# A change to a kernel

A Trainium2 kernel in Tile. Each change is traced through the code before it is run; then its result is given, and at the end why.

## The inputs

From the reference program:

~~~python
D_MODEL = 1024
BATCH = 1
SEQ = 1024
DEPTH = 1
N_META = 16
EPS = 1e-6
ATT_HEADS = 8
ATT_KV_HEADS = 2
ATT_GROUP = ATT_HEADS // ATT_KV_HEADS
HEAD_DIM = 64
WINDOW = 128
ATT_BLOCK = 128
ROPE_THETA = 10000.0
GLA_HEADS = 4
GLA_DK = 256
GLA_DV = 512
GLA_DK_HEAD = GLA_DK // GLA_HEADS
GLA_DV_HEAD = GLA_DV // GLA_HEADS
GLA_RANK = 16
GLA_TAU = 16.0
GLA_CHUNK = 16
D_FF = 2816
CONV_WIDTH = 3
ATT_Q = ATT_HEADS * HEAD_DIM
ATT_KV = ATT_KV_HEADS * HEAD_DIM
SPLIT_SIZES = (ATT_Q, ATT_KV, ATT_KV, GLA_DK, GLA_DK, GLA_DV, GLA_DV, GLA_RANK, D_MODEL, D_MODEL)
SPLIT_POINTS = tuple(int(s) for s in np.cumsum(SPLIT_SIZES)[:-1])
D_IN = int(sum(SPLIT_SIZES))
kernel_name = "hybrid_swa_sink_gla_convglu_block"
_first_inputs = setup_inputs
_narrow_inputs = setup_inputs
~~~

The reference program's inputs, by name, type and shape:

~~~text
x: float32 [1, 1024, 1024]
meta_tokens: float32 [16, 1024]
mix_norm: float32 [1, 1024]
w_in: float32 [1, 1024, 4368]
b_in: float32 [1, 4368]
w_alpha: float32 [1, 16, 256]
b_alpha: float32 [1, 256]
attn_sinks: float32 [1, 8]
gla_head_norm: float32 [1, 128]
w_proj_attn: float32 [1, 512, 1024]
w_proj_gla: float32 [1, 512, 1024]
w_out: float32 [1, 1024, 1024]
ffn_norm: float32 [1, 1024]
w_up: float32 [1, 1024, 5632]
conv_w: float32 [1, 3, 2816]
conv_b: float32 [1, 2816]
w_down: float32 [1, 2816, 1024]
final_norm: float32 [1024]
~~~

## The kernel

This version passes the check below.

~~~python
from contextlib import ExitStack
import concourse.bass as bass
import concourse.tile as tile
from concourse import mybir
from concourse.masks import make_identity
from concourse._compat import with_exitstack
F32 = mybir.dt.float32
F32R = mybir.dt.float32r
U8 = mybir.dt.uint8
I32 = mybir.dt.int32
AF = mybir.ActivationFunctionType
ALU = mybir.AluOpType
AX = mybir.AxisListType
PSUM = bass.MemoryType.PSUM
P = 128
D = 1024
KT = D // P
T = 1040
NM = 16
QS = 14
NQ = T - QS
NFF = 22
FF = 2816
EPS = 1e-6
NEG = -1.0e30
DECAY_MAX = 64.0
LAG = 1
SPAN = 33
ATT = (1, 0, 2, 3, 4, 5, 6, 7, 8)
CF = 512
POOL_X = (2, 4, 6, 8)
AQ, AK, AV, GQ, GK, GV, GR, GL, GA, GB = 0, 512, 640, 768, 1024, 1280, 1792, 2304, 2320, 3344
TILES = [(0, NM)] + [(NM + P * i, P) for i in range(8)]
CH_ALL = [(0, 272), (272, 384), (656, 384)]
CH_Q = [(14, 258), (272, 384), (656, 384)]
CH_E = [(14, 342), (356, 342), (698, 342)]
CH_V = [(16, 340), (356, 342), (698, 342)]
LEVELS = (64, 32, 16, 8, 4, 2)
@with_exitstack
def hybrid_block(ctx, tc, x, meta, mix_norm, w_in, b_in, w_alpha, b_alpha, sinks, ghn,
                 w_pa, w_pg, w_out, ffn_norm, w_up, conv_w, conv_b, w_down, fnorm,
                 rope_c, rope_s, masks, out):
    nc = tc.nc
    pe, act, dve, pool, sp = nc.tensor, nc.scalar, nc.vector, nc.gpsimd, nc.sync
    x = x[0]
    w_in, w_up, w_down, w_out = w_in[0], w_up[0], w_down[0], w_out[0]
    w_pa, w_pg, w_alpha = w_pa[0], w_pg[0], w_alpha[0]
    out = out[0]
    def f32(ap):
        return ap.bitcast(F32)
    cp = ctx.enter_context(tc.tile_pool(name="cp", bufs=1))
    big = ctx.enter_context(tc.tile_pool(name="big", bufs=1))
    wp = ctx.enter_context(tc.tile_pool(name="wp", bufs=2))
    dp = ctx.enter_context(tc.tile_pool(name="dp", bufs=1, space=bass.MemoryType.DRAM))
    ps = ctx.enter_context(tc.tile_pool(name="ps", bufs=1, space=PSUM))
    PB = {"mm": 3, "s": 2, "pt": 1, "pv": 2}
    def bank(tag, name):
        return ps.tile([P, 512], F32, tag=tag, bufs=PB[tag], name=name)
    def split(st, hi, lo):
        act.copy(hi, st)
        dve.tensor_tensor(lo, st, f32(hi), ALU.subtract)
    def strip(parts, nk, name):
        st = wp.tile([P, KT, P], F32, tag="wst", name=f"st_{name}")
        hi = wp.tile([P, KT, P], F32R, tag="whi", name=f"hi_{name}")
        lo = wp.tile([P, KT, P], F32R, tag="wlo", name=f"lo_{name}")
        for d, s in parts(st):
            sp.dma_start(d, s)
        split(st[:, :nk], hi[:, :nk], lo[:, :nk])
        return hi, lo
    def cols(w, c0, nk):
        return lambda st: [(st[:, :nk], w[:, c0:c0 + P].rearrange("(k p) n -> p k n", p=P))]
    def dense(wt, rh, rl, nk, n, name):
        hi, lo = wt
        o = bank("mm", f"d_{name}")
        for k in range(nk):
            pe.matmul(o[:, :n], hi[:, k, :], rh(k), start=(k == 0), stop=False)
            pe.matmul(o[:, :n], hi[:, k, :], rl(k), start=False, stop=False)
            pe.matmul(o[:, :n], lo[:, k, :], rh(k), start=False, stop=(k == nk - 1))
        return o
    def rsqrt_act(dst, ms, tmp):
        act.activation(tmp, ms, AF.Sqrt, bias=eps_c[:ms.shape[0]], scale=1.0)
        dve.reciprocal(dst, tmp)
    def rsqrt_newton(y, x, t, ti):
        dve.tensor_scalar(x, x, EPS, None, ALU.add)
        dve.tensor_scalar(ti, x.bitcast(I32), 1, None, ALU.logical_shift_right)
        dve.tensor_scalar(y.bitcast(I32), ti, -1.0, 1597463007.0, ALU.mult, ALU.add)
        for _ in range(3):
            dve.tensor_tensor(t, y, y, ALU.mult)
            dve.scalar_tensor_tensor(t, t, -0.5, x, ALU.mult, ALU.mult)
            dve.scalar_tensor_tensor(y, t, 1.5, y, ALU.add, ALU.mult)
    eps_c = cp.tile([P, 1], F32, name="eps_c")
    pool.memset(eps_c, EPS)
    warm = cp.tile([P, 1], F32, name="warm")
    act.activation(warm, eps_c, AF.Sqrt)
    ident = cp.tile([P, P], F32, name="ident")
    make_identity(nc, ident)
    uh = big.tile([P, KT, T], F32R, tag="A", name="uh")
    ul = big.tile([P, KT, T], F32R, tag="B", name="ul")
    xs = [big.tile([P, 4, D], F32, tag=t, name=f"xs{t}") for t in ("C1", "C2")]
    keep = tc.alloc_tile_pool(name="keep", bufs=1)
    ks_ = [[keep.tile([P, T], F32R, name=f"ks{kv}{z}") for z in range(2)] for kv in range(2)]
    vs_ = [keep.tile([P, 10, P], F32R, name=f"vs{kv}") for kv in range(2)]
    gq = keep.tile([P, 2, T], F32, name="gq")
    gk = keep.tile([P, 2, T], F32, name="gk")
    ebl = keep.tile([P, 9, 2], F32, name="ebl")
    at0 = keep.tile([NM, 4, NM], F32, name="at0")
    y0 = keep.tile([P, 4, 2], F32, name="y0")
    gate_d = dp.tile([20 * P, NQ], F32, name="gate_d")
    gv_d = dp.tile([T, 512], F32, name="gv_d")
    early = tc.alloc_tile_pool(name="early", bufs=1)
    gbc = early.tile([P, D], F32, name="gbc")
    crow = early.tile([P, P], F32, name="crow")
    ccol = cp.tile([P, P], F32, name="ccol")
    bcol = ccol[:, 0:32]
    fcol = ccol[:, 32:40]
    cwb = ccol[:, 40:128].rearrange("p (t f) -> p t f", t=4)
    def const_load():
        rows = [(0, 4, 0, b_in[0, AQ:AQ + 256].rearrange("(j p) -> j p", p=64)),
                (0, 4, 64, b_in[0, AQ + 256:AQ + 512].rearrange("(j p) -> j p", p=64)),
                (4, 5, 0, b_in[0, AK:AK + P].rearrange("(j p) -> j p", p=P)),
                (5, 9, 0, b_in[0, GQ:GQ + 512].rearrange("(j p) -> j p", p=P)),
                (9, 13, 0, b_in[0, GR:GR + 512].rearrange("(j p) -> j p", p=P)),
                (13, 29, 0, b_in[0, GA:GA + 2048].rearrange("(j p) -> j p", p=P)),
                (29, 31, 0, b_alpha[0].rearrange("(j p) -> j p", p=P)),
                (31, 32, 0, ghn[0].rearrange("(j p) -> j p", p=P)),
                (32, 40, 0, ffn_norm[0].rearrange("(j p) -> j p", p=P)),
                (40, 106, 0, conv_w[0].rearrange("t (f p) -> (t f) p", p=P)),
                (106, 128, 0, conv_b[0].rearrange("(f p) -> f p", p=P))]
        for a, b, c, v in rows:
            sp.dma_start(crow[a:b, c:c + v.shape[1]], v)
    def const_turn():
        tp = bank("pt", "ctp")
        pe.transpose(tp[:, :P], crow, ident)
        dve.tensor_copy(ccol, tp[:, :P])
    mkf = cp.tile([P, P], F32, name="mkf")
    mkn = cp.tile([P, P], F32, name="mkn")
    mkt = early.tile([P, P], F32, name="mkt")
    mk = cp.tile([P, P], U8, name="mk")
    mu = cp.tile([P, P], U8, name="mu")
    m0f = early.tile([2, NM], F32, name="m0f")
    m0 = cp.tile([2, NM], U8, name="m0")
    ones_m = cp.tile([P, P], F32, name="ones_m")
    ones_r = cp.tile([P, 1], F32, name="ones_r")
    def mask_make():
        pool.memset(ones_m, 1.0 / D)
        pool.memset(ones_r, 1.0)
        for t, sh, cm, st, base in ((mkf, [P, P], -1, 1, 0), (mkt, [P, P], 1, -1, 0), (m0f, [2, NM], 1, -1, QS)):
            pool.memset(t, 1.0)
            pool.affine_select(out=t, in_=t, compare_op=ALU.is_ge, fill=0.0, base=base,
                               pattern=[[st, sh[1]]], channel_multiplier=cm)
        pool.tensor_scalar(mkn, mkf, -1.0, 1.0, ALU.mult, ALU.add)
        pool.tensor_copy(mk, mkt)
        pool.tensor_copy(mu, mkf)
        pool.tensor_copy(m0, m0f)
    def x_load(i):
        t0, n = TILES[i]
        sp.dma_start(xs[(i % 8) // 4][:n, i % 4], meta if i == 0 else x[t0 - NM:t0 - NM + n])
    junk = early.tile([P, D], F32, name="junk")
    def x_norm(i):
        t0, n = TILES[i]
        xt = xs[(i % 8) // 4][:n, i % 4]
        ss = early.tile([P, 3], F32, tag="ss", bufs=4, name=f"ss{i}")
        act.activation(junk[:n], xt, AF.Square, scale=1.0 / 32.0, accum_out=ss[:n, 0:1])
        rsqrt_act(ss[:n, 2:3], ss[:n, 0:1], ss[:n, 1:2])
        if i in POOL_X:
            pool.tensor_tensor(xt, xt, gbc[:n], ALU.mult)
            dve.tensor_scalar(xt, xt, ss[:n, 2:3], None, ALU.mult)
        else:
            dve.scalar_tensor_tensor(xt, xt, ss[:n, 2:3], gbc[:n], ALU.mult, ALU.mult)
    def x_turn(i):
        t0, n = TILES[i]
        xt = xs[(i % 8) // 4][:n, i % 4]
        for h in range(2):
            tp = bank("s" if h else "pv", f"tp{i}_{h}")
            for k in range(4):
                pe.transpose(tp[:, k * P:k * P + n], xt[:, (h * 4 + k) * P:(h * 4 + k + 1) * P],
                             ident[:n, :n])
            tv = tp.rearrange("p (k n) -> p k n", k=4)[:, :, :n]
            hv = uh[:, h * 4:h * 4 + 4, t0:t0 + n]
            act.copy(hv, tv)
            dve.tensor_tensor(ul[:, h * 4:h * 4 + 4, t0:t0 + n], tv, f32(hv), ALU.subtract)
    def ur(t, c0, n):
        return lambda k: t[:, k, c0:c0 + n]
    def qparts(j):
        def f(st):
            return [(st[:, :, hf * 64:hf * 64 + 64],
                     w_in[:, AQ + (j + 4 * hf) * 64:AQ + (j + 4 * hf) * 64 + 64].rearrange(
                         "(k p) n -> p k n", p=P)) for hf in range(2)]
        return f
    def pparts(i):
        def f(st):
            return [(st[hf * 64:hf * 64 + 64, 0:4],
                     w_pa[hf * 256:hf * 256 + 256, i * P:i * P + P].rearrange("(j p) n -> p j n", p=64))
                    for hf in range(2)] + \
                   [(st[:, 4:8], w_pg[:, i * P:i * P + P].rearrange("(k p) n -> p k n", p=P))]
        return f
    def gplan(a, b):
        return [(f"g{g}", cols(w_in, (GR + g * P) if g < 4 else (GA + (g - 4) * P), KT), KT) for g in range(a, b)]
    plan = [("q4", cols(w_in, AK, KT), KT)] + [(f"q{j}", qparts(j), KT) for j in range(4)]
    plan += [(f"gk{s}", cols(w_in, GK + s * P, KT), KT) for s in range(2)]
    plan += gplan(0, 4)
    plan += [(f"gq{s}", cols(w_in, GQ + s * P, KT), KT) for s in range(2)]
    plan += gplan(4, 20)
    plan += [(f"p{i}", pparts(i), KT) for i in range(KT)]
    for z in range(2):
        plan += [(f"wo{i}_{z}", cols(w_out, i * P, KT), KT) for i in range(KT)]
    for f in range(NFF):
        plan += [(f"ua{f}", cols(w_up, f * P, KT), KT), (f"uv{f}", cols(w_up, FF + f * P, KT), KT)]
    ready = []
    def fetch(m=2):
        while len(ready) < m and plan:
            nm, parts, nk = plan.pop(0)
            ready.append((nm, strip(parts, nk, nm)))
    def take(name):
        fetch(1 if name == "q4" else 2)
        nm, wt = ready.pop(0)
        assert nm == name, (nm, name)
        return wt
    def run(name, chunks, consume, between=lambda c0: None):
        wt = take(name)
        for c0, n in chunks:
            between(c0)
            consume(dense(wt, ur(uh, c0, n), ur(ul, c0, n), KT, n, f"{name}_{c0}"), c0, n)
    mask_make()
    x_load(0)
    x_load(1)
    act.dma_start(gbc, mix_norm[0].partition_broadcast(P))
    x_load(2)
    x_norm(0)
    x_norm(1)
    for i in (3, 4):
        x_load(i)
    x_norm(2)
    x_turn(0)
    fetch(1)
    x_load(5)
    const_load()
    x_norm(3)
    x_turn(1)
    x_norm(4)
    x_turn(2)
    for i in (6, 7, 8):
        x_load(i)
    cs = early.tile([P, T], F32, name="cs")
    sn = early.tile([P, T], F32, name="sn")
    c1 = None
    def x_more(c0):
        if c0 == 0:
            const_turn()
            x_norm(5)
            x_turn(3)
        elif c0 == 272:
            x_norm(6)
            x_turn(4)
            x_norm(7)
            x_turn(5)
            fetch(1)
        else:
            x_norm(8)
            for i in (6, 7, 8):
                x_turn(i)
            for b in range(4):
                act.dma_start(cs[b * 32:b * 32 + 32], rope_c)
                act.dma_start(sn[b * 32:b * 32 + 32], rope_s[(b % 2) * 32:(b % 2) * 32 + 32])
    for j in (4, 0, 1, 2, 3):
        isk = j == 4
        o0 = 0 if isk else QS
        rt = early.tile([P, T], F32, tag="rt", bufs=2, name=f"rt{j}")
        rs = early.tile([P, T], F32, tag="rs", bufs=1, name=f"rs{j}")
        run(f"q{j}", CH_ALL if isk else CH_Q,
            lambda o, c0, n: act.activation(rt[:, c0:c0 + n], o[:, :n], AF.Identity,
                                            bias=bcol[:, j:j + 1], scale=1.0),
            x_more if isk else lambda c0: None)
        if isk:
            c1 = big.tile([P, 4, NQ], F32, tag="C1", name="c1")
        for b in range(4):
            act.dma_start(rs[b * 32:b * 32 + 32, o0:], rt[(b ^ 1) * 32:(b ^ 1) * 32 + 32, o0:])
        pool.tensor_tensor(rs[:, o0:], rs[:, o0:], sn[:, o0:], ALU.mult)
        dve.tensor_tensor(rt[:, o0:], rt[:, o0:], cs[:, o0:], ALU.mult)
        if isk:
            dve.tensor_tensor(rt, rt, rs, ALU.add)
            for kv in range(2):
                r, ro = slice(kv * 64, kv * 64 + 64), slice(64 - kv * 64, P - kv * 64)
                kh, kl = ks_[kv]
                act.copy(kh[r], rt[r])
                dve.tensor_tensor(kl[r], rt[r], f32(kh[r]), ALU.subtract)
                act.copy(kh[ro], rt[r])
                pool.tensor_copy(kl[ro], f32(kl[r]))
        else:
            dve.tensor_tensor(c1[:, j, :], rt[:, o0:], rs[:, o0:], ALU.add)
    early.release()
    bgq8 = cp.tile([P, 2], F32, name="bgq8")
    dve.tensor_scalar(bgq8, bcol[:, 5:7], 0.125, None, ALU.mult)
    tm = tc.alloc_tile_pool(name="tm", bufs=1)
    btm = tm.tile([P, 656], F32, name="btm")
    act.dma_start(btm[:, 0:P], b_in[0, AV:AV + P].partition_broadcast(P))
    act.dma_start(btm[:, P:640], b_in[0, GV:GV + 512].partition_broadcast(P))
    act.dma_start(btm[:, 640:656], b_in[0, GL:GL + 16].partition_broadcast(P))
    wal = tm.tile([NM, 256], F32, name="wal")
    act.dma_start(wal, w_alpha)
    glT = tm.tile([NM, T], F32, name="glT")
    vp = tm.tile([P, P], F32, name="vp")
    pool.memset(vp, 0.0)
    def evac_gq(dst, bias, scale, s):
        return lambda o, c0, n: act.activation(dst[:, s, c0:c0 + n], o[:, :n], AF.Identity,
                                               bias=bias, scale=scale)
    def split_v(i, n, src):
        for kv in range(2):
            sv = src[:n, kv * 64:kv * 64 + 64]
            hi = vs_[kv][:n, i, kv * 64:kv * 64 + 64]
            lo = vs_[kv][:n, i, 64 - kv * 64:P - kv * 64]
            act.copy(hi, sv)
            pool.tensor_tensor(lo, sv, f32(hi), ALU.subtract)
    def tm_weights(hf):
        th = tm.tile([P, KT, 328], F32R, tag="th", name=f"th{hf}")
        tl = tm.tile([P, KT, 328], F32R, tag="tl", name=f"tl{hf}")
        for k in range(KT):
            st = tm.tile([P, 328], F32, tag="tst", bufs=2, name=f"tst{hf}_{k}")
            r = slice(k * P, k * P + P)
            if hf == 0:
                sp.dma_start(st[:, 0:P], w_in[r, AV:AV + P])
                sp.dma_start(st[:, P:328], w_in[r, GV:GV + 200])
            else:
                sp.dma_start(st[:, 0:312], w_in[r, GV + 200:GV + 512])
                sp.dma_start(st[:, 312:328], w_in[r, GL:GL + 16])
            split(st, th[:, k, :], tl[:, k, :])
        return th, tl
    def tm_run(hf, th, tl):
        for i, (t0, n) in enumerate(TILES):
            o = bank("mm", f"tm{hf}_{i}")
            for k in range(KT):
                a, b = uh[:, k, t0:t0 + n], ul[:, k, t0:t0 + n]
                pe.matmul(o[:n, :328], a, th[:, k, :], start=(k == 0), stop=False)
                pe.matmul(o[:n, :328], a, tl[:, k, :], start=False, stop=False)
                pe.matmul(o[:n, :328], b, th[:, k, :], start=False, stop=(k == KT - 1))
            tv = tm.tile([P, 328], F32, tag="tv", bufs=2, name=f"tv{hf}_{i}")
            dve.tensor_tensor(tv[:n], o[:n, :328], btm[:n, hf * 328:hf * 328 + 328], ALU.add)
            if hf == 0:
                split_v(i, n, tv)
                sp.dma_start(gv_d[t0:t0 + n, 0:200], tv[:n, P:328])
                if i == 0:
                    act.dma_start(vp[P - NM:], tv[:NM, :P])
            else:
                sp.dma_start(gv_d[t0:t0 + n, 200:512], tv[:n, 0:312])
                gp = bank("s", f"gp{i}")
                pe.transpose(gp[:NM, :n], tv[:n, 312:328], ident[:n, :n])
                act.copy(glT[:, t0:t0 + n], gp[:NM, :n])
    def gate(g, between=lambda c0: None):
        def consume(o, c0, n):
            ev = keep.tile([P, 342], F32, tag="ev", bufs=2, name=f"gev{g}_{c0}")
            act.activation(ev[:, :n], o[:, :n], AF.Silu if g < 4 else AF.Identity,
                           bias=bcol[:, 9 + g:10 + g], scale=1.0)
            sp.dma_start(gate_d[g * P:g * P + P, c0 - QS:c0 - QS + n], ev[:, :n])
        run(f"g{g}", CH_E, consume, between)
    w0 = tm_weights(0)
    run("gk0", CH_ALL, evac_gq(gk, bcol[:, 7:8], 1.0, 0))
    run("gk1", CH_ALL, evac_gq(gk, bcol[:, 8:9], 1.0, 1))
    for g in range(4):
        gate(g)
    run("gq0", CH_ALL, evac_gq(gq, bgq8[:, 0:1], 0.125, 0))
    tm_run(0, *w0)
    split_v(9, P, vp)
    w1 = tm_weights(1)
    run("gq1", CH_ALL, evac_gq(gq, bgq8[:, 1:2], 0.125, 1))
    tm_run(1, *w1)
    tb = tm.tile([P, KT * 328], F32R, tag="th", name="tb")
    tq = tm.tile([P, KT * 328], F32R, tag="tl", name="tq")
    la = f32(tb)[:, :2 * T].rearrange("p (s t) -> p s t", s=2)
    zt = f32(tq)[:, :2 * T].rearrange("p (s t) -> p s t", s=2)
    for s in range(2):
        ba = bcol[:, 29 + s:30 + s]
        for c0, n in CH_ALL:
            o = bank("s", f"z{s}_{c0}")
            pe.matmul(o[:, :n], wal[:, s * P:s * P + P], glT[:, c0:c0 + n], start=True, stop=True)
            dve.tensor_scalar(zt[:, s, c0:c0 + n], o[:, :n], ba, 0.0, ALU.add, ALU.min)
            act.activation(la[:, s, c0:c0 + n], o[:, :n], AF.Abs, bias=ba, scale=1.0)
    act.activation(la, la, AF.Exp, scale=-1.0)
    act.activation(la, la, AF.Ln, bias=1.0, scale=1.0)
    dve.tensor_tensor(la, zt, la, ALU.subtract)
    for s in range(2):
        for t0, n in TILES:
            v = la[:, s, t0:t0 + n]
            dve.tensor_tensor_scan(v, ones_r.broadcast_to([P, n]), v, 0.0, ALU.mult, ALU.add)
    def lasts(s):
        return [la[:, s, NM - 1:NM], la[:, s, NM:].rearrange("p (c n) -> p c n", n=P)[:, :, P - 1]]
    for s in range(2):
        l0, l1 = lasts(s)
        dve.tensor_copy(ebl[:, 0:1, s], l0)
        dve.tensor_copy(ebl[:, 1:9, s], l1)
    lr = tm.tile([P, 9, 2], F32, name="lr")
    dve.tensor_copy(lr, ebl)
    act.activation(ebl, ebl, AF.Exp, scale=1.0 / 16)
    at = big.tile([P, 8, 4, P], F32, tag="C2", name="at")
    pool.memset(at, 0.0)
    pool.memset(at0, 0.0)
    def grams(c, lq, lk):
        t0, n = TILES[c]
        dst = at0 if c == 0 else at[:, c - 1]
        for z in range(2):
            r = slice(z * 64, z * 64 + 64)
            o = bank("pv", f"gm{c}_{z}").rearrange("p (s m) -> p s m", s=4)
            for s in range(2):
                pe.matmul(o[:n, s, :n], lk(r, s), lq(r, s), start=True, stop=True)
            dve.copy_predicated(dst[:n, z * 2:z * 2 + 2, :], mu[:n, :n].unsqueeze(1).broadcast_to([n, 2, n]),
                                o[:n, 0:2, :n])
    def middle(c0, t0, nch, n):
        w = nch * n
        qk = f32(tq)[:, :4 * w].rearrange("p (z s t) -> p z s t", z=2, s=2)
        for s in range(2):
            bv = la[:, s, t0:t0 + w].rearrange("p (c n) -> p c n", n=n)
            dve.tensor_tensor(qk[:, 0, s].rearrange("p (c n) -> p c n", n=n), bv,
                              bv[:, :, n // 2 - 1:n // 2].broadcast_to([P, nch, n]), ALU.subtract)
        act.activation(qk[:, 1], qk[:, 0], AF.Exp, scale=-1.0 / 16)
        act.activation(qk[:, 0], qk[:, 0], AF.Exp, scale=1.0 / 16)
        dve.tensor_tensor(qk[:, 0], qk[:, 0], gq[:, :, t0:t0 + w], ALU.mult)
        pool.tensor_tensor(qk[:, 1], qk[:, 1], gk[:, :, t0:t0 + w], ALU.mult)
        for c in range(nch):
            grams(c0 + c, lambda r, s: qk[r, 0, s, c * n:c * n + n], lambda r, s: qk[r, 1, s, c * n:c * n + n])
    gate(4)
    middle(0, 0, 1, NM)
    middle(1, NM, 4, P)
    gate(5)
    fl = tm.tile([P, 2], F32, name="fl")
    fi = tm.tile([1, 1], I32, name="fi")
    dve.tensor_reduce(fl[:, 0:1], lr.rearrange("p a b -> p (a b)"), AX.X, ALU.min)
    fp_ = bank("s", "flag")
    pe.transpose(fp_[:1, :P], fl[:, 0:1], ident)
    dve.tensor_reduce(fl[:1, 1:2], fp_[:1, :P], AX.X, ALU.min)
    dve.tensor_scalar(fi, fl[:1, 1:2], -16.0 * DECAY_MAX, None, ALU.is_lt)
    middle(5, NM + 4 * P, 4, P)
    gate(6)
    def levels(c, lmk):
        t0, n = TILES[c]
        b = la[:, :, t0:t0 + n]
        qc, kc = gq[:, :, t0:t0 + n], gk[:, :, t0:t0 + n]
        dst = at0 if c == 0 else at[:, c - 1]
        pool.memset(dst[:n], 0.0)
        def gram(lhs, qsl, oview, mask_i, m):
            mm = lmk[:n, mask_i * 64:mask_i * 64 + n // 2].rearrange("p (a m) -> p a m", m=m)
            for z in range(2):
                r = slice(z * 64, z * 64 + 64)
                o = bank("s", f"lg{c}_{mask_i}_{z}").rearrange("p (j m) -> p j m", j=4)
                for s in range(2):
                    pe.matmul(o[:n, s, :n // 2], lhs[r, s, :], qsl(r, s), start=True, stop=True)
                for s in range(2):
                    dve.copy_predicated(oview(z * 2 + s), mm,
                                        o[:n, s, :n // 2].rearrange("p (a m) -> p a m", m=m))
        for li, m in enumerate(LEVELS + (1,)):
            if m >= n:
                continue
            nb_ = n // (2 * m)
            e = tm.tile([P, 2, P], F32, tag="lv", bufs=1, name=f"lv{c}_{m}")
            bv = b.rearrange("p s (a m) -> p s a m", m=2 * m)
            ev = e[:, :, :n].rearrange("p s (a m) -> p s a m", m=2 * m)
            kv_ = kc.rearrange("p s (a m) -> p s a m", m=2 * m)
            qv_ = qc.rearrange("p s (a m) -> p s a m", m=2 * m)
            hi = 2 * m if m == 1 else m
            for s in range(2):
                rf = bv[:, s, :, hi - 1:hi].broadcast_to([P, nb_, m])
                pool.tensor_tensor(ev[:, s, :, :m], rf, bv[:, s, :, :m], ALU.subtract)
                pool.tensor_tensor(ev[:, s, :, m:], bv[:, s, :, m:], rf, ALU.subtract)
            act.activation(e[:, :, :n], e[:, :, :n], AF.Exp, scale=1.0 / 16)
            for s in range(2):
                pool.tensor_tensor(ev[:, s, :, :m], ev[:, s, :, :m], kv_[:, s, :, :m], ALU.mult)
                pool.tensor_tensor(ev[:, s, :, m:], ev[:, s, :, m:], (kv_ if m == 1 else qv_)[:, s, :, m:],
                                   ALU.mult)
            view = lambda z, q: dst[:n, z, :n].rearrange("p (a m) -> p a m", m=2 * m)[:, :, q]
            if m == 1:
                gram(kc, lambda r, s: qv_[r, s, :, 0:1], lambda z: view(z, slice(0, 1)), 6, 1)
                gram(e[:, :, :n], lambda r, s: qv_[r, s, :, 1:2], lambda z: view(z, slice(1, 2)), 7, 1)
            else:
                gram(e[:, :, :n], lambda r, s: ev[r, s, :, m:], lambda z: view(z, slice(m, 2 * m)), li, m)
    flag = nc.values_load(fi[0:1, 0:1], min_val=0, max_val=1)
    with tc.If(flag > 0):
        lmk = tm.tile([P, 512], U8, tag="lmk", name="lmk")
        lmf = tm.tile([P, 512], F32, tag="tv", bufs=2, name="lmf")
        sp.dma_start(lmf, masks)
        dve.tensor_copy(lmk, lmf)
        for c in range(9):
            levels(c, lmk)
    dq = f32(tq)[:, :2 * T].rearrange("p (s t) -> p s t", s=2)
    for s in range(2):
        act.activation(dq[:, s], la[:, s], AF.Exp, scale=1.0 / 16)
        dve.tensor_tensor(la[:, s, :NM], lr[:, 0, s:s + 1].broadcast_to([P, NM]), la[:, s, :NM], ALU.subtract)
        lc = la[:, s, NM:].rearrange("p (c n) -> p c n", n=P)
        dve.tensor_tensor(lc, lr[:, 1:, s].unsqueeze(2).broadcast_to([P, 8, P]), lc, ALU.subtract)
    for s in range(2):
        act.activation(la[:, s], la[:, s], AF.Exp, scale=1.0 / 16)
    pool.tensor_tensor(gk[:, 0], gk[:, 0], la[:, 0], ALU.mult)
    for s in range(2):
        dve.tensor_tensor(gq[:, s], gq[:, s], dq[:, s], ALU.mult)
    dve.tensor_tensor(gk[:, 1], gk[:, 1], la[:, 1], ALU.mult)
    tm.release()
    mix = tc.alloc_tile_pool(name="mix", bufs=1)
    snk = mix.tile([P, 8], F32, name="snk")
    snk8 = mix.tile([P, 8], F32, name="snk8")
    act.dma_start(snk, sinks[0].partition_broadcast(P))
    dve.tensor_scalar(snk8, snk, 8.0, None, ALU.mult)
    def attn(i, kv):
        t0, n = (QS, 2) if i == 0 else TILES[i]
        q0 = t0 - QS
        nk = NM if i == 0 else P
        r, ro = slice(kv * 64, kv * 64 + 64), slice(64 - kv * 64, P - kv * 64)
        kh, kl = ks_[kv]
        qs = mix.tile([P, 4, P], F32R, tag="qs", bufs=2, name=f"qs{i}_{kv}")
        qv = c1[r, :, q0:q0 + n]
        act.copy(qs[r, :, :n], qv)
        dve.tensor_tensor(qs[ro, :, :n], qv, f32(qs[r, :, :n]), ALU.subtract)
        yield
        sm = mix.tile([P, 4, P], F32, tag="sm", bufs=2, name=f"sm{i}_{kv}")
        smv = sm[:n, :, :nk]
        if i < 2:
            pool.memset(sm[:n], NEG)
        for hp in range(2):
            o = bank("s", f"s{i}_{kv}_{hp}").rearrange("p (j m) -> p j m", j=2)
            if i == 0:
                k0, k1, oc = 0, NM, 0
            elif i == 1:
                k0, k1, oc = 0, NM + P, P - NM
            else:
                k0, k1, oc = t0 - P, t0 + P, 0
            for jj in range(2):
                j = hp * 2 + jj
                ov = o[:n, jj, oc:oc + k1 - k0]
                pe.matmul(ov, qs[:, j, :n], kh[:, k0:k1], start=True, stop=False)
                pe.matmul(ov, qs[:, j, :n], kl[:, k0:k1], start=False, stop=True)
            hs = slice(hp * 2, hp * 2 + 2)
            if i == 0:
                dve.copy_predicated(sm[:n, hs, :NM], m0[:n].unsqueeze(1).broadcast_to([n, 2, NM]), o[:n, :, :NM])
            else:
                act.copy(sm[:, hs, oc:P], o[:, :, oc:P])
                dve.copy_predicated(sm[:, hs, :], mk[:, :P].unsqueeze(1).broadcast_to([P, 2, P]),
                                    o[:, :, P:2 * P])
        st4 = mix.tile([P, 8, 4], F32, tag="st4", bufs=2, name=f"st4_{i}_{kv}")
        mx, nb, sm4, es, rc = (st4[:n, z, :] for z in range(5))
        sk = slice(kv * 4, kv * 4 + 4)
        dve.tensor_reduce(mx, smv, AX.X, ALU.max)
        dve.tensor_tensor(mx, mx, snk8[:n, sk], ALU.max)
        dve.tensor_scalar(nb, mx, -0.125, None, ALU.mult)
        dve.tensor_tensor(es, snk[:n, sk], nb, ALU.add)
        for j in range(4):
            act.activation(sm[:n, j, :nk], sm[:n, j, :nk], AF.Exp, bias=nb[:, j:j + 1], scale=0.125,
                           accum_out=sm4[:, j:j + 1])
        act.activation(es, es, AF.Exp)
        dve.tensor_tensor(rc, sm4, es, ALU.add)
        dve.reciprocal(rc, rc)
        dve.tensor_tensor(smv, smv, rc.unsqueeze(2).broadcast_to([n, 4, nk]), ALU.mult)
        yield
        pt = bank("pt", f"pt{i}_{kv}")
        ptv = pt.rearrange("p (j m) -> p j m", j=4)[:nk, :, :n]
        for j in range(4):
            pe.transpose(pt[:nk, j * P:j * P + n], sm[:n, j, :nk], ident[:n, :n])
        pr = [mix.tile([P, 4, P], F32R, tag=f"pr{z}", bufs=1, name=f"pr{z}_{i}_{kv}") for z in range(4)]
        hf = mix.tile([P, 4, P], F32R, tag="hf", bufs=1, name=f"hf{i}_{kv}")
        lf = mix.tile([P, 4, P], F32, tag="lf", bufs=1, name=f"lf{i}_{kv}")
        hv, lv = hf[:nk, :, :n], lf[:nk, :, :n]
        act.copy(hv, ptv)
        if i == 0:
            lv = pr[1][:nk, :, :n]
            dve.tensor_tensor(lv, ptv, f32(hv), ALU.subtract)
            blocks = [(0, hv), (0, lv)]
        else:
            mb, mn = mkf.unsqueeze(1).broadcast_to([P, 4, P]), mkn.unsqueeze(1).broadcast_to([P, 4, P])
            dve.tensor_tensor(lv, ptv, f32(hv), ALU.subtract)
            dve.tensor_tensor(pr[0], ptv, mb, ALU.mult)
            dve.tensor_tensor(pr[1], ptv, mn, ALU.mult)
            pool.tensor_tensor(pr[2], lv, mb, ALU.mult)
            pool.tensor_tensor(pr[3], lv, mn, ALU.mult)
            vi = 9 if i == 1 else i - 1
            blocks = [(i, pr[0]), (vi, pr[1]), (i, pr[2]), (vi, pr[3])]
        yield
        pv = bank("pv", f"pv{i}_{kv}").rearrange("p (j m) -> p j m", j=4)[:, :, :n]
        for bi, (vi, a) in enumerate(blocks):
            pe.matmul(pv, vs_[kv][:nk, vi, :], a, start=(bi == 0), stop=(bi == len(blocks) - 1))
        yt = mix.tile([P, 4, P], F32, tag="yt", bufs=1, name=f"yt{i}_{kv}")
        act.copy(yt[r, :, :n], pv[ro])
        dve.tensor_tensor(c1[r, :, q0:q0 + n], pv[r], yt[r, :, :n], ALU.add)
    state = [None]
    def gla(c):
        t0, n = TILES[c]
        a = at0 if c == 0 else at[:, c - 1]
        gvt = mix.tile([P, 512], F32, tag="gvt", bufs=2, name=f"gvt{c}")
        sp.dma_start(gvt[:n], gv_d[t0:t0 + n])
        grt = mix.tile([P, 4, P], F32, tag="grt", bufs=1, name=f"grt{c}")
        j0 = QS if c == 0 else 0
        q0 = t0 + j0 - QS
        sp.dma_start(grt[:, :, :n - j0], gate_d[0:4 * P, q0:q0 + n - j0].rearrange("(h p) n -> p h n", p=P))
        yield
        if c < 8:
            tp = bank("pt", f"gtp{c}")
            for s in range(2):
                pe.transpose(tp[:n, s * P:s * P + P], gk[:, s, t0:t0 + n], ident)
            ktm = mix.tile([P, 256], F32, tag="ktm", bufs=1, name=f"ktm{c}")
            act.copy(ktm[:n], tp[:n, :256])
        on = mix.tile([P, 512], F32, tag="on", bufs=1, name=f"on{c}")
        sq = mix.tile([P, 512], F32, tag="osq", bufs=1, name=f"osq{c}")
        ms = mix.tile([P, 4, 4], F32, tag="ms", bufs=2, name=f"ms{c}")
        mi = mix.tile([P, 4], I32, tag="mi", bufs=2, name=f"mi{c}")
        onv = on.rearrange("p (s z d) -> p s z d", s=2, z=2)
        for z in range(2):
            r = slice(z * 64, z * 64 + 64)
            ob = bank("pv", f"go{c}_{z}").rearrange("p (s d) -> p s d", s=4)
            for s in range(2):
                h = 2 * s + z
                pe.matmul(ob[:n, s, :], a[:n, z * 2 + s, :n], gvt[:n, h * P:h * P + P], start=True, stop=(c == 0))
                if c:
                    pe.matmul(ob[:n, s, :], gq[r, s, t0:t0 + n], state[0][r, s, :], start=False, stop=True)
            act.copy(onv[:n, :, z, :], ob[:n, 0:2, :])
        yield
        if c < 8:
            sd = bank("s", f"sd{c}")
            for h in range(4):
                r = slice((h % 2) * 64, (h % 2) * 64 + 64)
                pe.matmul(sd[r, (h // 2) * P:(h // 2) * P + P], ktm[:n, h * 64:h * 64 + 64],
                          gvt[:n, h * P:h * P + P], start=True, stop=True)
            new = mix.tile([P, 2, P], F32, tag="state", bufs=2, name=f"state{c}")
            if c == 0:
                act.copy(new, sd[:, :256].rearrange("p (s m) -> p s m", s=2))
            else:
                for s in range(2):
                    dve.scalar_tensor_tensor(new[:, s, :], state[0][:, s, :], ebl[:, c, s:s + 1],
                                             sd[:, s * P:s * P + P], ALU.mult, ALU.add)
            state[0] = new
        act.activation(sq[:n], on[:n], AF.Square, scale=float(P) ** -0.5)
        dve.tensor_reduce(ms[:n, 0], sq[:n].rearrange("p (h d) -> p h d", h=4), AX.X, ALU.add)
        rsqrt_newton(ms[:n, 1], ms[:n, 0], ms[:n, 2], mi[:n])
        dve.tensor_tensor(on[:n].rearrange("p (h d) -> p h d", h=4), on[:n].rearrange("p (h d) -> p h d", h=4),
                          ms[:n, 1].unsqueeze(2).broadcast_to([n, 4, P]), ALU.mult)
        yield
        ot = bank("pt", f"got{c}").rearrange("p (h m) -> p h m", h=4)
        for h in range(4):
            pe.transpose(ot[:, h, :n], on[:n, h * P:h * P + P], ident[:n, :n])
        dve.scalar_tensor_tensor(y0 if c == 0 else at[:, c - 1], ot[:, :, j0:n], bcol[:, 31:32],
                                 grt[:, :, :n - j0], ALU.mult, ALU.mult)
    at_side = [(i, attn(i, kv)) for i in ATT for kv in range(2)]
    gl_side = [(c, gla(c)) for c in range(9)]
    todo = at_side[:8]
    rest = at_side[8:]
    while rest or gl_side:
        todo += rest[:1] + gl_side[:1]
        rest, gl_side = rest[1:], gl_side[1:]
    live, done = [], set()
    slot = [0, 0]
    total, span = len(todo), SPAN
    def between(c0=0):
        for it in list(live):
            if (slot[0] - it[1]) % LAG == 0 and next(it[0], "end") == "end":
                live.remove(it)
                done.add(it[2])
        slot[0] += 1
        while slot[1] < total and slot[1] * span < slot[0] * total:
            g = todo[slot[1]][1]
            slot[1] += 1
            next(g)
            live.append((g, slot[0], slot[1] - 1))
    yh, yl = uh[:, :, QS:], ul[:, :, QS:]
    def split_y(dh, dl, src):
        act.copy(dh, src)
        dve.tensor_tensor(dl, src, f32(dh), ALU.subtract)
    def split_z(z):
        t0, n = CH_E[z]
        v = slice(t0 - QS, t0 - QS + n)
        split_y(yh[:, 0:4, v], yl[:, 0:4, v], c1[:, :, v])
        if z == 0:
            split_y(yh[:, 4:8, 0:2], yl[:, 4:8, 0:2], y0)
        a, b = (max(v.start - 2, 0), v.stop - 2)
        while a < b:
            c, e = a // P, min(b, (a // P + 1) * P)
            w = slice(a + 2, e + 2)
            split_y(yh[:, 4:8, w], yl[:, 4:8, w], at[:, c, :, a - c * P:e - c * P])
            a = e
    zs = [0, 1, 2]
    def last(c0):
        between(c0)
        if zs and c0 > CH_E[zs[0]][0]:
            t0, n = CH_E[zs[0]]
            if all(k in done for k, (i, _) in enumerate(todo) if TILES[i][0] < t0 + n):
                split_z(zs.pop(0))
    for g in range(7, 20):
        gate(g, last if g == 19 else between)
    while live or slot[1] < total:
        between()
    while zs:
        split_z(zs.pop(0))
    mix.release()
    keep.release()
    p2 = tc.alloc_tile_pool(name="p2", bufs=1)
    mh = [big.tile([P, 4, NQ], F32R, tag=t, name=f"mh{t}") for t in ("C1", "C2")]
    ml = p2.tile([P, KT, NQ], F32R, name="ml")
    hT = p2.tile([P, KT, NQ], F32, name="hT")
    def x_in(i):
        t0, n = TILES[i]
        xt = p2.tile([P, D], F32, tag="xt", bufs=1, name=f"x2_{i}")
        j0 = QS if i == 0 else 0
        sp.dma_start(xt[:n], meta if i == 0 else x[t0 - NM:t0 - NM + n])
        for h in range(2):
            tp = bank("s", f"tx{i}_{h}").rearrange("p (k n) -> p k n", k=4)
            for k in range(4):
                pe.transpose(tp[:, k, :n], xt[:n, (h * 4 + k) * P:(h * 4 + k + 1) * P], ident[:n, :n])
            act.copy(hT[:, h * 4:h * 4 + 4, t0 + j0 - QS:t0 + n - QS], tp[:, :, j0:n])
    for i in range(KT):
        hi, lo = take(f"p{i}")
        if i:
            x_in(i)
        for t0, n in CH_E:
            c0 = t0 - QS
            ms_ = []
            for gi in range(2):
                sg = p2.tile([P, 342], F32, tag=f"sg{gi}", bufs=2, name=f"sg{gi}_{i}_{c0}")
                g = 4 + gi * 8 + i
                sp.dma_start(sg[:, :n], gate_d[g * P:g * P + P, c0:c0 + n])
                act.activation(sg[:, :n], sg[:, :n], AF.Sigmoid)
                o = dense((hi[:, gi * 4:gi * 4 + 4], lo[:, gi * 4:gi * 4 + 4]), lambda k: yh[:, gi * 4 + k, c0:c0 + n], lambda k: yl[:, gi * 4 + k, c0:c0 + n],
                          4, n, f"pj{gi}_{i}_{c0}")
                dve.tensor_tensor(sg[:, :n], sg[:, :n], o[:, :n], ALU.mult)
                ms_.append(sg)
            pool.tensor_tensor(ms_[0][:, :n], ms_[0][:, :n], ms_[1][:, :n], ALU.add)
            mv = mh[i // 4][:, i % 4, c0:c0 + n]
            act.copy(mv, ms_[0][:, :n])
            dve.tensor_tensor(ml[:, i, c0:c0 + n], ms_[0][:, :n], f32(mv), ALU.subtract)
    x_in(0)
    x_in(8)
    sqa = [p2.tile([P, 342], F32, tag=f"sq{z}", bufs=1, name=f"sqa{z}") for z in range(3)]
    def wout(i, wt, zs):
        for z in zs:
            t0, n = CH_E[z]
            c0 = t0 - QS
            o = dense(wt, lambda k: mh[k // 4][:, k % 4, c0:c0 + n], lambda k: ml[:, k, c0:c0 + n], KT, n,
                      f"wo{i}_{c0}")
            hv = hT[:, i, c0:c0 + n]
            dve.tensor_tensor(hv, hv, o[:, :n], ALU.add)
            if i == 0:
                act.activation(sqa[z][:, :n], hv, AF.Square)
            else:
                sq = p2.tile([P, 342], F32, tag="sg0", bufs=2, name=f"sq{i}_{z}")
                act.activation(sq[:, :n], hv, AF.Square)
                pool.tensor_tensor(sqa[z][:, :n], sqa[z][:, :n], sq[:, :n], ALU.add)
    u2h = big.tile([P, KT, NQ], F32R, tag="A", name="u2h")
    u2l = big.tile([P, KT, NQ], F32R, tag="B", name="u2l")
    def norm2(z):
        t0, n = CH_E[z]
        c0 = t0 - QS
        ac = sqa[z]
        o = bank("s", f"n2_{z}")
        pe.matmul(o[:, :n], ones_m, ac[:, :n], start=True, stop=True)
        act.activation(ac[:, :n], o[:, :n], AF.Sqrt, bias=eps_c, scale=1.0)
        dve.reciprocal(ac[:, :n], ac[:, :n])
        for i in range(KT):
            ut = p2.tile([P, 342], F32, tag="sg1", bufs=2, name=f"ut{z}_{i}")
            dve.scalar_tensor_tensor(ut[:, :n], hT[:, i, c0:c0 + n], fcol[:, i:i + 1], ac[:, :n],
                                     ALU.mult, ALU.mult)
            act.copy(u2h[:, i, c0:c0 + n], ut[:, :n])
            (dve if i % 2 else pool).tensor_tensor(u2l[:, i, c0:c0 + n], ut[:, :n], f32(u2h[:, i, c0:c0 + n]),
                                                   ALU.subtract)
    for zs in ((0, 1), (2,)):
        for i in range(KT):
            wout(i, take(f"wo{i}_{zs[0] // 2}"), zs)
        if zs == (0, 1):
            norm2(0)
            norm2(1)
    norm2(2)
    ha = [big.tile([P, 4, D], F32, tag=t, name=f"ha{t}") for t in ("C1", "C2")]
    for i in range(8):
        for h in range(2):
            tp = bank("pv" if h else "pt", f"th{i}_{h}")
            for k in range(4):
                pe.transpose(tp[:, k * P:k * P + P], hT[:, h * 4 + k, 2 + i * P:2 + i * P + P], ident)
            (dve.tensor_copy if h else act.copy)(ha[i // 4][:, i % 4, h * 512:h * 512 + 512], tp)
    p2.release()
    fp = tc.alloc_tile_pool(name="fp", bufs=1)
    G = 2
    def up(f):
        wa, wv = take(f"ua{f}"), take(f"uv{f}")
        av = fp.tile([P, NQ], F32, tag="av", bufs=1, name=f"av{f}")
        cv = fp.tile([P, NQ], F32, tag="cv", bufs=2, name=f"cv{f}")
        gh = fp.tile([P, D], F32R, tag="gh", bufs=3, name=f"gh{f}")
        gl = fp.tile([P, D], F32R, tag="gl", bufs=3, name=f"gl{f}")
        def part_a(z):
            t0, n = CH_E[z]
            c0 = t0 - QS
            o = dense(wa, lambda k: u2h[:, k, c0:c0 + n], lambda k: u2l[:, k, c0:c0 + n], KT, n, f"ua{f}_{c0}")
            act.copy(av[:, c0:c0 + n], o[:, :n])
            act.activation(cv[:, c0:c0 + n], o[:, :n], AF.Identity, bias=cwb[:, 3, f:f + 1], scale=cwb[:, 2, f:f + 1])
            c1_, e = max(c0, 2), c0 + n
            w = cv[:, c1_:e]
            dve.scalar_tensor_tensor(w, av[:, c1_ - 1:e - 1], cwb[:, 1, f:f + 1], w, ALU.mult, ALU.add)
            dve.scalar_tensor_tensor(w, av[:, c1_ - 2:e - 2], cwb[:, 0, f:f + 1], w, ALU.mult, ALU.add)
            act.activation(w, w, AF.Gelu_apprx_tanh)
        def part_v(z):
            t0, n = CH_V[z]
            c0 = t0 - QS
            w = cv[:, c0:c0 + n]
            o = dense(wv, lambda k: u2h[:, k, c0:c0 + n], lambda k: u2l[:, k, c0:c0 + n], KT, n, f"uv{f}_{c0}")
            dve.tensor_tensor(w, w, o[:, :n], ALU.mult)
            act.copy(gh[:, c0 - 2:c0 - 2 + n], w)
            dve.tensor_tensor(gl[:, c0 - 2:c0 - 2 + n], w, f32(gh[:, c0 - 2:c0 - 2 + n]), ALU.subtract)
        for p, z in (((0, 0), (0, 1), (1, 0), (1, 1), (0, 2), (1, 2)) if f == 0 else
                     ((0, 0), (0, 1), (0, 2), (1, 0), (1, 1), (1, 2))):
            (part_v if p else part_a)(z)
        st = wp.tile([P, KT, P], F32, tag="wst", name=f"std{f}").rearrange("p k n -> p (k n)")
        sp.dma_start(st, w_down[f * P:f * P + P])
        dh = fp.tile([P, D], F32R, tag="dh", bufs=3, name=f"dh{f}")
        dl = fp.tile([P, D], F32R, tag="dl", bufs=3, name=f"dl{f}")
        split(st, dh, dl)
        return gh, gl, dh, dl
    def final(i, fs):
        hv = ha[i // 4][:, i % 4, :]
        fo = fp.tile([P, NQ], F32, tag="cv" if i % 2 else "fo", bufs=2, name=f"fo{i}")
        dve.tensor_tensor(fs[:, 2:3], fs[:, 0:1], fs[:, 1:2], ALU.add)
        rsqrt_act(fs[:, 3:4], fs[:, 2:3], fs[:, 4:5])
        if i == 7:
            for c in range(0, D, 512):
                dve.scalar_tensor_tensor(fo[:, c:c + 512], hv[:, c:c + 512], fs[:, 3:4], fbc[:, c:c + 512],
                                         ALU.mult, ALU.mult)
                sp.dma_start(out[i * P:i * P + P, c:c + 512], fo[:, c:c + 512])
            return
        act.activation(fo[:, CF:D], hv[:, CF:], AF.Identity, scale=fs[:, 3:4])
        pool.tensor_tensor(fo[:, CF:D], fo[:, CF:D], fbc[:, CF:], ALU.mult)
        dve.scalar_tensor_tensor(fo[:, :CF], hv[:, :CF], fs[:, 3:4], fbc[:, :CF], ALU.mult, ALU.mult)
        sp.dma_start(out[i * P:i * P + P], fo[:, :D])
    def down(grp, gn, last):
        held = None
        for i in range(8):
            hv = ha[i // 4][:, i % 4, :]
            for h in range(2):
                o = bank("pv" if h else "s", f"dn{gn}_{i}_{h}")
                hs = slice(h * 512, h * 512 + 512)
                ts = slice(i * P, i * P + P)
                for gi, (gh, gl, dh, dl) in enumerate(grp):
                    pe.matmul(o, gh[:, ts], dh[:, hs], start=(gi == 0), stop=False)
                    pe.matmul(o, gh[:, ts], dl[:, hs], start=False, stop=False)
                    pe.matmul(o, gl[:, ts], dh[:, hs], start=False, stop=(gi == len(grp) - 1))
                dve.tensor_tensor(hv[:, hs], hv[:, hs], o, ALU.add)
                if last:
                    if h == 0:
                        jk = fp.tile([P, NQ], F32, tag="av", bufs=1, name=f"jk2_{i}")
                        fs = fp.tile([P, 5], F32, tag="fs", bufs=2, name=f"fs{i}")
                    act.activation(jk[:, hs], hv[:, hs], AF.Square, scale=1.0 / 32.0, accum_out=fs[:, h:h + 1])
            if last:
                if held:
                    final(*held)
                held = (i, fs)
        if last:
            final(*held)
    fbc = fp.tile([P, D], F32, name="fbc")
    act.dma_start(fbc, fnorm.partition_broadcast(P))
    for f0 in range(0, NFF, G):
        grp = [up(f) for f in range(f0, f0 + G)]
        down(grp, f0, f0 + G >= NFF)
    fp.release()
_INS = ['x', 'meta_tokens', 'mix_norm', 'w_in', 'b_in', 'w_alpha', 'b_alpha', 'attn_sinks', 'gla_head_norm',
        'w_proj_attn', 'w_proj_gla', 'w_out', 'ffn_norm', 'w_up', 'conv_w', 'conv_b', 'w_down', 'final_norm']
_OUTS = [((1, 1024, 1024), 'float32')]
def _constants():
    import numpy as np
    inv = (10000.0 ** (-np.arange(32) / 32.0)).astype(np.float32)
    ang = (np.arange(T, dtype=np.float32)[:, None] * inv[None, :]).astype(np.float32).astype(np.float64)
    cos = np.ascontiguousarray(np.cos(ang).T.astype(np.float32))
    sin = np.sin(ang).T.astype(np.float32)
    sin2 = np.ascontiguousarray(np.concatenate([-sin, sin], 0))
    r = np.arange(P)
    masks = np.zeros((P, 8 * 64), np.float32)
    for li, m in enumerate(LEVELS):
        second = r[(r // m) % 2 == 1]
        masks[:, li * 64:li * 64 + 64] = ((r[:, None] // (2 * m) == second[None, :] // (2 * m))
                                          & ((r[:, None] // m) % 2 == 0))
    even, odd = r[0::2], r[1::2]
    masks[:, 6 * 64:7 * 64] = r[:, None] == even[None, :]
    masks[:, 7 * 64:8 * 64] = (r[:, None] == odd[None, :]) | (r[:, None] == odd[None, :] - 1)
    return {"rope_c": cos, "rope_s": sin2, "masks": masks}
def kernel(**inputs):
    import numpy as _np
    import concourse.bacc as _bacc
    import concourse.tile as _tile
    from concourse import mybir as _mybir
    from concourse.bass_utils import run_bass_kernel_spmd as _run
    nc = _bacc.Bacc("TRN2", target_bir_lowering=False, num_devices=1)
    arrays, args = {}, []
    named = [(n, _np.ascontiguousarray(inputs[n])) for n in _INS] + list(_constants().items())
    for name, a in named:
        arrays[f"in_{name}_dram"] = a
        args.append(nc.dram_tensor(f"in_{name}_dram", a.shape, _mybir.dt.from_np(a.dtype), kind="ExternalInput").ap())
    for i, (shape, dtype) in enumerate(_OUTS):
        dt = _mybir.dt.from_np(_np.dtype(dtype))
        args.append(nc.dram_tensor(f"out_{i}_dram", shape, dt, kind="ExternalOutput").ap())
    with _tile.TileContext(nc) as tc:
        hybrid_block(tc, *args)
    r = _run(nc, [arrays], core_ids=[0])
    got = tuple(r.results[0][f"out_{i}_dram"] for i in range(len(_OUTS)))
    return got[0]
~~~

## The check

Each version is built for the chip and then run in the instruction-level simulator with its race detector on. The run must end, and the outputs must be finite and agree with the reference within bounds. A version can fail by a data race, a semaphore race, a deadlock, NaN or inf, wrong values, a read of memory that it has not written, or a refusal by the build. The simulator fills memory that was never written with NaN and refuses most reads of bytes that still belong to an earlier tile. Tile gives a tile its slot at its first write; tiles of one tag take their slots in the order in which the code first writes them, while other ready work may be reordered; a deadlock over slots is found when the kernel is built.

## Change 1, to the kernel above

~~~diff
--- before.py
+++ after.py
@@ -24,7 +24,8 @@
 EPS = 1e-6
 NEG = -1.0e30
 DECAY_MAX = 64.0
-LAG = 1
+LAG = 2
+LEAD = 1
 SPAN = 33
 ATT = (1, 0, 2, 3, 4, 5, 6, 7, 8)
 CF = 512
@@ -634,11 +635,12 @@
                                  grt[:, :, :n - j0], ALU.mult, ALU.mult)
     at_side = [(i, attn(i, kv)) for i in ATT for kv in range(2)]
     gl_side = [(c, gla(c)) for c in range(9)]
-    todo = at_side[:8]
-    rest = at_side[8:]
-    while rest or gl_side:
-        todo += rest[:1] + gl_side[:1]
-        rest, gl_side = rest[1:], gl_side[1:]
+    todo = [*at_side[:2 * LEAD]]
+    rest, gs = at_side[2 * LEAD:], gl_side[:]
+    while rest or gs:
+        k = -(-len(rest) // max(len(gs), 1))
+        todo += rest[:k] + gs[:1]
+        rest, gs = rest[k:], gs[1:]
     live, done = [], set()
     slot = [0, 0]
     total, span = len(todo), SPAN
~~~

### Trace

1. The diff, hunk by hunk.
 - Constants: `LAG` goes from 1 to 2 and `LEAD = 1` is new. `LAG` is read only in `between`, so it sets how far apart the segments of each live generator are traced.
 - `todo`: the head becomes `at_side[:2]`, then each round adds `k` attention items and one GLA item. This touches the order of `mix` tags `qs`, `sm`, `pr0..3`, `hf`, `lf`, `yt`, `gvt`, `grt`, `on`, `ktm`, `state`, and PSUM tags `s` (2), `pt` (1), `pv` (2). Shapes and indices stay as they were.

2. Does `todo` still hold every item? `at_side` has 18 items and `gl_side` has 9. After the head, `rest` is 16 and `gs` is 9, so `k = -(-16 // 9) = 2`. The pairs (14,8), (12,7), (10,6), (8,5), (6,4), (4,3) also give 2. Then (2,2) and (1,1) give 1. The total is 2 + 16 + 9 = 27. With attention items named a0..a17 and GLA items g0..g8, GLA sits at indices 4, 7, 10, 13, 16, 19, 22, 24, 26. Nothing is lost or repeated.

3. Start times. Item m starts at the first call s with `slot[1] * span < slot[0] * total`, that is 33m < 27s, so at most one item starts per call.
 - a0..a3 start at 1, 2, 3, 4; g0 at 5; a4 7; a5 8; g1 9; a6 10; a7 12; g2 13; a8 14; a9 15; g3 16.
 - a10 18, a11 19, g4 20, a12 21, a13 23, g5 24, a14 25, a15 26, g6 27, a16 29, g7 30, a17 31, g8 32.
 
 Gates 7 to 19 give 13 × 3 = 39 calls, so all of these are reached.

4. Segment times. The loop over `live` tests `(slot[0] - it[1]) % LAG == 0` before `slot[0] += 1`. An item started at s runs its later segments at calls s+1, s+3 and s+5. Inside a call, older items go first, and starts come last.

5. Does the recurrence through `state[0]` keep its order? `gla(c)` reads it at s+1 and replaces it at s+3. The tightest pair is g7 (start 30) and g8 (start 32): g7 replaces it at call 33, and g8 reads it at call 33. g7 is earlier in `live`, so g8 sees the state of chunk 7. The other gaps are 3 or 4, so their reads come a call or more later. Values are in order.

6. Can `sm` (2 slots) stall? It is written at s+1 and last read by the `pt` transposes at s+3. Item n+2 starts at least two calls after n, so its write at call s+3 or later is traced after item n's transposes. a0 and a2 meet in call 4, with a0 first. `qs` lives from s to s+1 and is looser still. `ktm` lives from s+1 to s+3, and the next write is never traced before that read. These three close.

7. What about `pr0..3`, which have `bufs=1`? They are written in the third segment (s+3), and read by `pe.matmul(pv, vs_[kv][:nk, vi, :], a, ...)` in the fourth (s+5). When the next attention item starts one call later, its write at s+4 is traced ahead of that read. First case: a1 writes `pr0` in call 5, and a0's matmuls are in call 6. Is that already a cycle? a0's matmuls need a `pv` bank, its own `pr` tiles and `vs_`. None waits for a1, and other ready work may be reordered, so this inversion only delays a1. It does keep a1's `pt` bank occupied until a0's product is done, because `dve.tensor_tensor(pr[0], ptv, mb, ALU.mult)` reads that bank.

8. `on` also has one slot. It is first written by `act.copy(onv[:n, :, z, :], ob[:n, 0:2, :])` at s+1 and last read by the `got` transposes at s+5. For gaps of 4, the next write falls in the same call as that read, behind it. For gaps of 3 the next write comes one call too early. Two such pairs need care:
 - g2/g3: g3 copies in call 17, g2 transposes in call 18. In call 18 g2 (start 13) precedes a9 (start 15), whose `pt` fill depends on a8's product at call 19. `got2` is ahead of that `pt` tile, so g2 can finish.
 - g5/g6: calls 28 and 29, with a15's `pt` in call 29 behind g5. It resolves likewise.
 
 g6/g7: g7 copies in call 31, g6 transposes in call 32. a15's product is in call 31 ahead of g7, and a16's `pt` in call 32 is behind g6. No cycle there.

9. The last pair has gap 2: g7 starts at 30 and g8 at 32. The calls from 33 on, in traced order:
 - call 33: g7 computes its state and norm; g8 fills banks `go8_0` and `go8_1` (tag `pv`) and copies them into `on8`.
 - call 34: a16 (start 29) runs its fourth segment, with `pv8_0`; a17 (start 31) runs its third, with `pt8_1` and new `pr` tiles.
 - call 35: g7 runs its fourth segment, with bank `got7` (tag `pt`), reading `on7`.
 - call 36: a17's product.

 The a16 entry follows from 33 - 29 = 4, the a17 entry from 33 - 31 = 2, and g7's from 34 - 30 = 4.

10. Follow the waits of step 9.
 - `on8` needs the only `on` slot, which `on7` holds until the `got7` transposes.
 - `got7` needs the only `pt` slot. `pt8_1` is first written earlier in code and must have that slot first. g8 allocates no `gtp` bank, since `if c < 8` is false, and nothing lies between them.
 - `pt8_1` is freed after its products into `pr[0]` and `pr[1]` have read it. Item 17 has i = 8, so it takes the `else` branch. Those tiles need the slots that a16's `pr` tiles hold until a16's `pv` matmuls.
 - a16's matmuls need a `pv` bank. `go8_0` and `go8_1` come before it in the tag and take both banks. Each is freed only by its copy into `on8`.
 
 The chain returns to `on8`.

11. Could reordering open the loop? a16 cannot overtake both `go8` banks in tag `pv`, and `got7` cannot overtake `pt8_1` in tag `pt`, because first writes within a tag follow the code. The remaining links are reads that free a slot. ScalarE, VectorE and TensorE can be idle and the four links still wait on one another. The Trainium skill's PSUM page gives a partition 8 banks, and `PB` uses 3 + 2 + 1 + 2 = 8, so no spare bank exists either.

12. Remaining places. `grt` (1 slot) is loaded at s and read at s+5, so g8's load waits for `got7` as well; it adds a waiter, not another cause. `gvt` is last read at s+3, with two slots, and g(c+2) starts later than that. `split_z` runs only for items in `done`, so its reads of `c1`, `at` and `y0` would follow their writers. No shape or footprint grows.

13. Weighing. The item list, state order and values hold up. The cycle `on8` → `got7` → `pt8_1` → a16's `pv` → `go8` → `on8` rests on tag order alone and holds on every schedule. It would be met while slots are assigned, before any output exists. The forecast is a slot deadlock reported when the kernel is built.

Verdict before the run: it deadlocks (chance of passing: 4 in 100).

### Result

The version deadlocked.

~~~text
DeadlockException: Deadlock detected!
Tile grt8_6245 (needed by I-6246, InstDMACopy from kernel.py::588) is waiting for a slot of tag 'grt' of pool 'mix' (bufs=1); all of that tag's slots are held by grt7_6096.
Tile on8_6298 (needed by I-6307, InstTensorCopy from kernel.py::609) is waiting for a slot of tag 'on' of pool 'mix' (bufs=1); all of that tag's slots are held by on7_6145.
Tile pv8_0_6348 (needed by I-6349, InstMatmult from kernel.py::575) is waiting for a slot of tag 'pv' of pool 'ps' (bufs=2); all of that tag's slots are held by go8_0_6302, go8_1_6308.
Tile pr0_8_1_6361 (needed by I-6369, InstTensorTensor from kernel.py::566) is waiting for a slot of tag 'pr0' of pool 'mix' (bufs=1); all of that tag's slots are held by pr0_8_0_6203.
Tile pr2_8_1_6363 (needed by I-6371, InstTensorTensor from kernel.py::568) is waiting for a slot of tag 'pr2' of pool 'mix' (bufs=1); all of that tag's slots are held by pr2_8_0_6205.
Tile pr3_8_1_6364 (needed by I-6372, InstTensorTensor from kernel.py::569) is waiting for a slot of tag 'pr3' of pool 'mix' (bufs=1); all of that tag's slots are held by pr3_8_0_6206.
Tile got7_6401 (needed by I-6402, InstMatmult from kernel.py::633) is waiting for a slot of tag 'pt' of pool 'ps' (bufs=1); all of that tag's slots are held by pt8_1_6356.
Tile hi_p2_6741 (needed by I-6746, InstTensorCopy from kernel.py::61) is waiting for a slot of tag 'whi' of pool 'wp' (bufs=2); all of that tag's slots are held by hi_p0_6487, hi_p1_6622.
Tile st_p4_7006 (needed by I-7009, InstDMACopy from kernel.py::68) is waiting for a slot of tag 'wst' of pool 'wp' (bufs=2); all of that tag's slots are held by st_p2_6740, st_p3_6873.
Tile d_pj1_0_342_6686 (needed by I-6687, InstMatmult from kernel.py::77) is waiting for a slot of tag 'mm' of pool 'ps' (bufs=3); all of that tag's slots are held by d_pj0_0_0_6632, d_pj0_0_342_6669, d_pj1_0_0_6649.
[cut]
~~~

## Trying a fix

Steps 9 and 10 found it: `on8` behind `on7`, `got7` behind `pt8_1`, `pr0_8_1` behind `pr0_8_0`, `pv8_0` behind `go8_0` and `go8_1`. `grt8` only waits along. A second `on` slot cuts the ring; placing the squares in the spent `gvt` repays its 2048 bytes.

~~~diff
--- before.py
+++ after.py
@@ -594,6 +594,6 @@
             ktm = mix.tile([P, 256], F32, tag="ktm", bufs=1, name=f"ktm{c}")
             act.copy(ktm[:n], tp[:n, :256])
-        on = mix.tile([P, 512], F32, tag="on", bufs=1, name=f"on{c}")
-        sq = mix.tile([P, 512], F32, tag="osq", bufs=1, name=f"osq{c}")
+        on = mix.tile([P, 512], F32, tag="on", bufs=2, name=f"on{c}")
+        sq = gvt
         ms = mix.tile([P, 4, 4], F32, tag="ms", bufs=2, name=f"ms{c}")
         mi = mix.tile([P, 4], I32, tag="mi", bufs=2, name=f"mi{c}")
~~~

`on8` takes the slot of `on6`, whose transposes come in call 32. The `go8` banks then drain, a16's product frees the `pr` tiles, and `pt8_1` gives way to `got7` and `grt8`. The new risk is the overwrite of `gvt`: its last matmul readers are traced earlier, and its slot is still freed by s+3. `mix` keeps its size. LAG, LEAD and the item order stay, and the later calls show no second ring. Chance of passing: 92 in 100.

The patched version passed the check.

The pass bears out that a second `on` slot opens the ring, with `LAG = 2`, `LEAD = 1` and the new `todo` kept; the patched version was not run on a chip. The patch cures the fault. It gives up the separate `osq` scratch, so the squares wait for the last matmuls that read `gvt`. No run tested whether both slots fit without that. Second slots for `pr0` and `pr1`, an untested place, would break another link.

## Why change 1 failed

First writes of one tag follow the code, so a tile whose slot is held by a reader that itself waits cannot be passed; the rule comes from the check's text. Before the change, `LAG = 1` and a head of eight attention items started g7, a16 and g8 at calls 29, 30 and 31. The transposes that free `on` were then traced in call 32 ahead of g8's copy in that same call.

On a chip. The build stops while the instructions are being ordered, so no program exists and nothing reaches a chip.

The trace in hindsight. Steps 9 and 10 decided it, and the pass of the patched version agrees with them. One slip stands in step 8. "whose `pt` fill depends on a8's product" is wrong: the fill needs only the `pt` slot; emptying it through the `pr` tiles waits for that product. It does not touch the verdict.

To carry over. When a change alters the lag or the start order of interleaved generators, compute the call of each segment down to the last items, and check for every tag, with all its slots counted, whether the next write is traced before the last read of the tile whose slot it takes, and whether that read waits, through slots of other tags in SBUF or PSUM, for the write itself.
